# A change to a kernel

A Trainium2 kernel in raw Bass. Each change is traced through the code before it is run; then its result is given, and at the end why.

## The inputs

From the reference program:

~~~python
D_MODEL = 1024
BATCH = 1
SEQ = 512
DEPTH = 2
GRID_W = 64
CTX_LEN = 256
N_EVEN = (DEPTH + 1) // 2
N_ODD = DEPTH // 2
EPS = 1e-6
ML_HEADS = 4
ML_DK = 64
ML_DV = 128
ML_CHUNK = 64
SC_WIDTH = D_MODEL // 2
CONV_K = 3
HYB_SIZES = (ML_HEADS * ML_DK, ML_HEADS * ML_DK, ML_HEADS * ML_DV, ML_HEADS * ML_DV, 4 * ML_HEADS, SC_WIDTH, SC_WIDTH, SC_WIDTH)
HYB_IN = sum(HYB_SIZES)
HYB_OUT = ML_HEADS * ML_DV + SC_WIDTH
ATT_HEADS = 16
KV_HEADS = 4
HEAD_DIM = 64
ATT_IN = (ATT_HEADS + 2 * KV_HEADS) * HEAD_DIM
Q_BLOCK = 128
ROPE_THETA = 10000.0
MLP_HIDDEN = 4 * D_MODEL
D_MIX = D_MODEL
D_POOL = D_MIX // 2
D_SGU = D_MIX // 2
POOL_WINDOWS = (2, 4, 8, 16)
N_POOL_GROUPS = len(POOL_WINDOWS)
POOL_GROUP_DIM = D_POOL // N_POOL_GROUPS
CHUNK = 128
SGU_HEADS = 4
SGU_HEAD_DIM = D_SGU // SGU_HEADS
D_IN = D_POOL + 2 * D_SGU
D_FF = 2816
CONV_WIDTH = 3
N_MOD = 6
DEEPNORM_ALPHA = (2.0 * DEPTH) ** 0.25
DEEPNORM_BETA = (8.0 * DEPTH) ** -0.25
LN_EPS = 1e-5
def setup_inputs(seed=0):
    out = dict(first_inputs(seed))
    for name, value in second_inputs(seed + 1).items():
        if name != "x":
            out[name + "_2"] = value
    return out
def setup_inputs(seed=0):
    import zlib
    import numpy as np
    out = dict(_drawn_inputs(seed))
    spreads = {}
    factors = {'mlstm_norm_g': 4.865, 'q_norm_g': 8.0, 'k_norm_g': 8.0}
    for name, (base, spread) in spreads.items():
        noise = np.random.default_rng([zlib.crc32(name.encode()), seed]).standard_normal(out[name].shape)
        drawn = base * np.exp(spread * noise) if base else spread * noise
        out[name] = __import__('jax').numpy.asarray(drawn.astype(out[name].dtype))
    for name, factor in factors.items():
        out[name] = (out[name] * factor).astype(out[name].dtype)
    return out
~~~

## The kernel

This version passes the check below. Parts that the changes do not touch are left out, as marked.

~~~python
from contextlib import ExitStack
import numpy as np
import concourse.bass as bass
from concourse import mybir
ALU = mybir.AluOpType
ACT = mybir.ActivationFunctionType
AX = mybir.AxisListType
F32 = mybir.dt.float32
F32R = mybir.dt.float32r
P = 128
D = 1024
KD = D // P
# ... lines 13 to 54 left out
class At:
    def __init__(self, c, i=None, s=0):
        self.c, self.i, self.s = c, i, s
    def __add__(self, n):
        return At(self.c + n, self.i, self.s)
    def __mod__(self, n):
        assert self.i is None or self.s % n == 0
        return self.c % n
    def __floordiv__(self, n):
        assert self.i is None or self.s % n == 0
        return At(self.c // n, self.i, self.s // n)
    def times(self, n):
        return At(self.c * n, self.i, self.s * n)
    def value(self):
        return self.c if self.i is None else self.i * self.s + self.c
    def positive(self):
        assert self.i is None or self.c > 0, "a loop's first wait would be for nothing"
        return self.c > 0
def wait(eng, sem, at):
    if not isinstance(at, At):
        at = At(at)
    if at.positive():
        eng.wait_ge(sem, at.value())
def build(nc, xin, cvec, wstream, adaw, firstw, vecs_d, consts_d, rope_d, poolw_d, sguw_d, rows_d, out):
    ctx = ExitStack()
    with ctx:
# ... lines 81 to 86 left out
        Wraw = sb("Wraw", [P, 4, D], where=ws)
        ws.close()
        Wlo = sb("Wlo", [P, 4, D], F32R)
# ... lines 90 to 221 left out
        w_hi, w_lo, tile_done = map(sem, ("w_hi", "w_lo", "tile_done"))
# ... lines 223 to 260 left out
        FULL, LAT = (0, NT), (NC, NT)
# ... lines 262 to 278 left out
        FIRST_AT = (8, 10, 0, 2, 4, 6)
        def mod_row(i):
            return G[i % 2][0:2, 0:2 * P]
        def kept_row(i, u):
            at = 2 * P * (i % 3) + P * u
            return rows[1 + i // 3][0:2, at:at + P]
        def mod_col(i):
            return (B6[:, 0:8], B6[:, 512:520], G[1][:, 512:520])[i // 2][:, 4 * (i % 2):4 * (i % 2) + 4]
        F_PART = ((0, NC), (NC, NT))
        F_NORM = ((0, 1, S_N1), (1, 0, S_N2))
        def f_bank(p):
            return B4[:, NC:2 * NC] if p == 0 else B4[:, 2 * NC:2 * NC + NX]
        def f_cols(p):
            return B6[:, 0:2] if p == 0 else B6[:, NX:NX + 4]
        def f_small(p):
            return RCOL[:, 0:2] if p == 0 else RCOL[:, 2:6]
        def turned_values(l, t):
            return B6[:, 0:NX] if l == 0 else (B6, B4)[t % 2][:, NX:2 * NX]
        def e_cols(p):
            return B4[:, 0:8] if p == 0 else B6[:, 512:520]
        def e_tile(t, u):
            return G[t % 2][:, NC:NT] if u < 2 else (B4, B6)[u - 2][:, 0:NX]
        def blk(i):
            return slice(P * i, P * (i + 1))
        def place(bank, k, parts_=slice(0, P)):
            at = 512 * (k // 3) + (DV + 1) * (k % 3)
            return bank[parts_, at:at + DV + 1]
        def unit(t):
            return t + 4 if 9 <= t < 21 else t - 12 if 21 <= t < 25 else t
        def conv(j):
            return [x[:, j % 2, :] for x in (mixc if j < 2 else mixb)]
        H_M0, H_M1 = 0, 32
        def h_s(l):
            return 64 + NF * l
        block = ctx.enter_context(nc.Block())
        @block.sync
        def _(sp):
            sp.dma_start(VEC[:, :], vecs_d).then_inc(small_in, 16)
            def first(i):
                n = FIRST_AT[i]
                sp.dma_start(FIRST[:, n:n + 2, :], firstw[:, n:n + 2, :]).then_inc(first_in[i], 16)
            first(0)
            first(1)
            for v in range(2):
                sp.dma_start(CB[:, v, :], cvec[v]).then_inc(c_in, 16)
            for v in range(2):
                sp.dma_start(X[:, 4 * v:4 * v + 4, :], xin[:, 4 * v:4 * v + 4, :]).then_inc(x_in[v], 16)
            sp.dma_start(CON[:, :], consts_d).then_inc(const_in, 16)
# ... lines 327 to 333 stand in the diff
            def stream(a, b):
                n = (b - a) // 4
                if n > 1:
                    with sp.Fori(0, n) as i:
                        for j in range(4):
                            load(At(a + j, i, 4))
                for u in range(a + (4 * n if n > 1 else 0), b):
                    load(At(u))
            for u in range(4):
                load(At(u))
            for u in range(4, N_HYB + 3):
                load(At(u))
            sp.wait_ge(pv_done, 2 * MH)
            sp.dma_start(X[:, 0:4, :], xin[:, 0:4, :]).then_inc(x_back[0], 16)
            for u in range(N_HYB + 3, T_HOUT + 6):
                load(At(u))
            sp.wait_ge(src_ready, 8 * S_MIX + 8)
            sp.dma_start(X[:, 4:8, :], xin[:, 4:8, :]).then_inc(x_back[1], 16)
            stream(T_HOUT + 6, T_ATT + 4)
            sp.wait_ge(tile_free[1], T_ATT // 2)
            sp.dma_start(ROPE[:, :, :], rope_d).then_inc(late_in, 16)
            stream(T_ATT + 4, T_S)
            for l in range(2):
                t0 = T_S + l * N_S
                stream(t0, t0 + 6)
                sp.wait_ge(src_ready, 8 * s_set(l, 0) + 8)
                sp.dma_start(POW[:, :, :], poolw_d[l]).then_inc(late_in, 16)
                sp.dma_start(SW[:, :, :], sguw_d[l]).then_inc(late_in, 16)
                sp.dma_start(ROW[:, :, :], rows_d[l]).then_inc(late_in, 16)
                stream(t0 + 6, t0 + N_S)
            for p in range(2):
                for k in range(KD):
                    sp.wait_ge(ln_x_ready, KD * p + k + 1)
                    sp.dma_start(out[:, k, cols(p)], X[:, k, NC + 256 * p:NC + 256 * (p + 1)]).then_inc(out_dma, 16)
            sp.wait_ge(out_dma, 2 * 16 * KD)
        @block.gpsimd
        def _(pool):
            def load(n):
                wait(pool, ada_used, n + -(N_FIRST + 1))
                pool.dma_start(Araw[:, n % 2, :], adaw[bass.ds(n.value(), 1), :, :].rearrange("a p n -> p (a n)")
                               if n.i is not None else adaw[n.c]).then_inc(ada_raw[n % 2], 16)
            for n in range(2):
                load(At(N_FIRST + n))
            with pool.Fori(0, (2 * ADA - N_FIRST - 2) // 2) as i:
                for j in range(2):
                    load(At(N_FIRST + 2 + j, i, 2))
            pool.wait_ge(cb_free, 1)
            pool.dma_start(CB[:, 0, :], cvec[2]).then_inc(c2_in, 16)
# ... lines 382 to 385 left out
        def _(pe):
            def product(t, src, rng, kt=KD, from_group=False):
                wait(pe, w_lo, t + 1)
# ... lines 389 to 398 left out
                last.then_inc(tile_done, 1)
            def first_products(t, src, rng, sem, at, kt=KD, between=None, order=None):
                lag = 3 if rng == FULL else 4
                for n in range(kt + lag):
                    if between is not None:
                        between(n)
                    for e, nth in ((0, n), (1, n - lag)):
# ... lines 406 to 410 left out
                        if nth == 0:
                            wait(pe, w_lo, u + 1)
# ... lines 413 to 422 left out
                        if nth == kt - 1:
                            last.then_inc(tile_done, 1)
# ... lines 425 to 488 left out
            def edge_end(e, t0, src, kt):
                for p in range(2):
                    for j in range(4):
                        t = At(t0 + j)
                        if p == 0:
                            wait(pe, w_lo, t + 1)
# ... lines 495 to 498 left out
                        elif j >= 2:
# ... lines 500 to 502 left out
                        last.then_inc((e_a_done, tile_done)[p], 1)
# ... lines 504 to 507 left out
            def edge_start(e, t0, src, sset):
                for p, lag in ((0, A_LAG), (1, B_LAG if e else B_LAG0)):
                    for n in range(KD + lag[3]):
# ... lines 511 to 514 left out
                        for u in range(4):
# ... lines 516 to 519 left out
                            if k == 0:
                                if p == 0:
                                    wait(pe, w_lo, t + 1)
                                    if u < 2:
                                        pe.wait_ge(e_a_used, 4 * e + 3 + u)
                                elif u < 2:
# ... lines 526 to 532 left out
                            if p == 1 and k == KD - 1:
                                last.then_inc(tile_done, 1)
# ... lines 535 to 555 left out
            def full_end(f, t0, src):
                for p in range(2):
                    for j in range(2):
                        t = At(t0 + j)
                        if p == 0:
                            wait(pe, w_lo, t + 1)
# ... lines 562 to 566 left out
                        last.then_inc((f_a_done, tile_done)[p], 1)
                        if p == 1 and j == 0:
                            full_spread(f, 0)
            def full_start(f, t0, src):
                for p in range(2):
                    for k in range(KD):
# ... lines 573 to 576 left out
                        for u in range(2):
                            t = At(t0 + u)
                            if k == 0 and p == 0:
                                wait(pe, w_lo, t + 1)
# ... lines 581 to 588 left out
                            if p == 1 and k == KD - 1:
                                last.then_inc(tile_done, 1)
# ... lines 591 to 597 left out
            def mlp(t0, h, hid, rng, sset, h0_, edge):
                src = tiles(h) if rng == FULL else latent(h)
                hsrc = tiles(hid) if rng == FULL else latent(hid)
                def chunk(i, c0):
# ... lines 602 to 604 left out
                    elif c0 == 0:
# ... lines 606 to 612 left out
                    split = rng == FULL and c0 == n - 1
                    for m in range(2, KD - 2 if split else KD):
                        product(At(u0 + CH + m, i, 2 * CH), hsrc, rng)
                    if split:
# ... lines 617 to 785 left out
            for t in range(N_ATT):
# ... lines 787 to 789 left out
                elif t > 1:
# ... lines 791 to 873 left out
            for l in range(2):
# ... lines 875 to 898 left out
                    for i in range(4):
                        last = pe.transpose(turned_values(l, t)[:, i * P:(i + 1) * P], T[:, n % 2, i * P:(i + 1) * P],
                                            ident)
                    last.then_inc(v_turned, 1)
                for t in range(N_MIX):
                    if t == 0 and l == 0:
                        first_products(At(t0), src, LAT, src_ready, At(8 * s_set(l, 0)))
                    elif t == 0:
                        edge_start(2, t0, src, s_set(l, 0))
                        turn_values(0)
                        turn_values(1)
                    elif t > 1 and l == 0 or t > 3:
                        product(At(t0 + t), src, LAT, from_group=l == 1 and t < 6)
                    if l == 0 and 1 <= t < 5:
                        turn_values(t - 1)
                    if l == 1 and t == 4:
                        turn_values(2)
                        turn_values(3)
                    if t in POOL_SLOT:
                        pool_product(POOL_SLOT.index(t))
                    if t >= 8:
                        gate_product(t - 8)
                src = latent(ms)
                first_products(At(t0 + N_MIX), src, LAT, src_ready, At(8 * s_set(l, 1)), order=SOUT_K)
                for m in range(2, 4):
                    product(At(t0 + N_MIX + m), src, LAT)
                edge_end(1 + 2 * l, t0 + N_MIX + 4, src, KD)
                t1 = t0 + N_MIX + N_OUT
                src, hsrc = latent(hs), latent(hid2)
                for c0, n_up in ((0, CH), (1, CH), (2, NF - 2 * CH)):
                    t = t1 + 24 * c0
                    if c0 == 0:
                        edge_start(1 + 2 * l, t, src, s_set(l, 2))
                    else:
                        first_products(At(t), src, LAT, src_ready, At(8 * s_set(l, 2)))
                    for j in range(4 if c0 == 0 else 2, 2 * n_up):
                        product(At(t + j), src, LAT, from_group=c0 == 0 and j < 6)
                    t += 2 * n_up
                    first_products(At(t), hsrc, LAT, hid_ready, At(h_s(l) + 8 * c0), kt=n_up)
                    for m in range(2, 4 if c0 == 2 else KD):
                        product(At(t + m), hsrc, LAT, kt=n_up)
                    if c0 == 2:
                        edge_end(2 + 2 * l, t + 4, hsrc, n_up)
                if l == 1:
                    edge_stats(4, 1)
                    edge_spread(4, 1)
        @block.scalar
        def _(act):
# ... lines 947 to 952 stand in the diff
                    split_hi(t + 2)
                wait(act, tile_done, t + 1)
            def keep_row(i):
                act.wait_ge(row_done, i + 1)
                for u in range(2):
                    last = act.activation(kept_row(i, u), mod_row(i)[:, P * u:P * (u + 1)], ACT.Copy)
                last.then_inc(row_kept, 1)
            def first_square(k):
                if k > 2:
                    act.wait_ge(acc_used, k - 2)
                act.activation((RS if k == 0 else SQ[:, k % 2, :])[:, 0:NT], X[:, k, :], ACT.Square).then_inc(sq_ready, 1)
            def first_deviation():
                act.wait_ge(col_done, 1)
                act.activation(RCOL[:, 0:TT], B4[:, 0:TT], ACT.Sqrt, scale=1.0 / D,
                               bias=VEC[:, VEC_AT["eps"]:VEC_AT["eps"] + 1]).then_inc(std_ready, 1)
            def first_upper(k):
                act.wait_ge(nt_ready, k + 1)
                act.wait_ge(shift_ready, k // 4 + 1)
                for a, b in parts(FULL):
                    v = 1 if a == 0 else 0
                    last = act.activation(h0[0][:, k, a:b], T[:, k % 2, a:b], ACT.Identity, bias=MOD[:, 0, v, k:k + 1])
                last.then_inc(nhi_ready, 1)
            def full_square(f, k, p=None):
                a, b = FULL if p is None else F_PART[p]
                if p == 0:
                    act.wait_ge(f_a_used, 2 * f + k - 5)
                used = k - 2 if k < 6 or p == 0 else 4 if k == 6 else 5
                if k > 2:
                    act.wait_ge(f_acc, 9 * f + used)
                dst = RS if k == 0 else SQ[:, k % 2, :]
                act.activation(dst[:, a:b], X[:, k, a:b], ACT.Square).then_inc(f_sq, 1)
            def full_edge(f, t0):
                par, which, _ = F_NORM[f]
                dst = (h1, h2)[f]
                def std(p):
                    act.wait_ge(f_col, 2 * f + p + 1)
                    act.activation(f_small(p), f_cols(p), ACT.Sqrt, scale=1.0 / D,
                                   bias=VEC[:, VEC_AT["eps"]:VEC_AT["eps"] + 1]).then_inc(f_std, 1)
                def upper(p, k):
                    a, b = F_PART[p]
                    act.wait_ge(f_t, 16 * f + 8 * p + k + 1)
                    act.activation(dst[0][:, k, a:b], T[:, k % 2, a:b], ACT.Identity,
                                   bias=MOD[:, par, 1 - p, which * 24 + k:which * 24 + k + 1]).then_inc(f_hi, 1)
                for m in range(6):
                    split_hi(At(t0 + m + 2))
                    if m:
                        freed(act, At(t0 + m - 1))
                        full_square(f, m - 1)
                split_hi(At(t0 + 8))
                freed(act, At(t0 + 5))
                full_square(f, 5)
                split_hi(At(t0 + 9))
# ... lines 1005 to 1011 left out
                split_hi(At(t0 + 10))
# ... lines 1013 to 1019 left out
            def mlp(t0, hid, rng, h0_, after, edge=None):
                a0, b0 = rng
                off = 0 if rng == FULL else NC
                def chunk(i, c0, last=False):
                    for j in range(CH):
# ... lines 1025 to 1028 left out
                        evac(t, split=not (c0 == 0 and j < (1 if rng == FULL else 2)))
# ... lines 1030 to 1036 left out
                    for m in range(KD):
                        split_hi(At(t0 + 16 * c0 + CH + m + 2, i, 16))
# ... lines 1039 to 1057 left out
            def edge(e, t0, upper):
# ... lines 1059 to 1074 left out
                for m in range(4):
                    split_hi(At(t0 + m - 2))
# ... lines 1077 to 1079 left out
                split_hi(At(t0 + 2))
                freed(act, At(t0 - 1))
                edge_square(e, None, 3)
                split_hi(At(t0 + 3))
# ... lines 1084 to 1104 left out
                split_hi(At(t0 + 4))
                upper(0, 0)
                upper(0, 1)
                split_hi(At(t0 + 5))
# ... lines 1109 to 1112 left out
                split_hi(At(t0 + 6))
                upper(0, 4)
                split_hi(At(t0 + 7))
# ... lines 1116 to 1165 left out
            split_hi(At(0))
            first_upper(1)
            split_hi(At(1))
# ... lines 1169 to 1223 left out
            for t in range(N_HYB):
# ... lines 1225 to 1231 left out
                evac(At(t))
# ... lines 1233 to 1245 left out
                elif t < 3:
                    act.activation(HQ[:, t - 1, :], g, ACT.Copy).then_inc(tile_free[t % 2], 1)
                elif t < 5:
                    act.activation(HK[:, t - 3, :], g, ACT.Copy).then_inc(tile_free[t % 2], 1)
                elif t < 9:
# ... lines 1251 to 1253 left out
                elif t < 17 and t % 2 == 1:
# ... lines 1255 to 1257 left out
                elif t >= 21:
# ... lines 1259 to 1280 left out
            act.wait_ge(tile_done, N_HYB)
# ... lines 1282 to 1289 left out
            for t in range(N_ATT):
                evac(At(T_ATT + t), split=t > 0)
# ... lines 1292 to 1301 left out
                else:
# ... lines 1303 to 1306 left out
                    elif n < 4:
# ... lines 1308 to 1334 left out
                    act.wait_ge(at_done, 3 * n + 2 + e % 2)
                act.activation(PR[:, e % 4, :], SB[e % 3][:, 0:NT], ACT.Exp, bias=NM[:, e:e + 1],
                               scale=QR[:, e:e + 1], accum_out=ZS[:, e:e + 1]).then_inc(aexp_done, 1)
            def keep_sums(j):
                act.wait_ge(az_done, j + 1)
                if j == 0:
                    act.wait_ge(qk_ready, 10)
                wait(act, apv_used, j)
                act.activation(RZ, B6[:, 0:NX], ACT.Copy).then_inc(az_used, 1)
            def attended_upper(j):
                act.wait_ge(apv_used, j + 1)
                act.activation(ao[0][:, j, :], AO, ACT.Copy).then_inc(ao_hi_ready, 1)
            weigh(0)
            weigh(1)
            for n in range(2 * AH):
                if n % 2 == 0:
                    wait(act, apv_done, n // 2 - 1)
                for part in range(2):
                    act.wait_ge(at_done, 3 * n + part + 1)
                    act.activation(PT[:, n // 2 % 2, 4 * part:4 * part + 4, n % 2, :],
                                   turned_at(n, part).rearrange("p (i t) -> p i t", t=P),
                                   ACT.Copy).then_inc(at_used_act, 1)
                if n + 1 < 2 * AH:
                    weigh(2 * n + 2)
                    weigh(2 * n + 3)
                if n % 4 == 0 and n > 0:
                    keep_sums(n // 4 - 1)
                if n % 4 == 2 and n > 4:
                    attended_upper(n // 4 - 1)
            keep_sums(7)
            attended_upper(7)
            edge(0, T_AOUT + 4, rms_upper)
            def enter(k):
                if k == 0:
                    act.wait_ge(mods, 4)
                act.activation(T[:, k % 2, 0:NX], X[:, k, NC:NT], ACT.Identity, scale=GAIN[:, 0, 0, 0, k:k + 1],
                               bias=MOD[:, 0, 0, k:k + 1]).then_inc(ln_f_ready, 1)
                act.activation(hs[0][:, k, :], X[:, k, NC:NT], ACT.Identity, scale=GAIN[:, 0, 0, 0, k:k + 1],
                               bias=MOD[:, 0, 0, k:k + 1]).then_inc(ln_hi_ready, 1)
            mlp(T_MLP1, hid1, LAT, H_M1, enter, edge=0)
            for l in range(2):
                t0 = T_S + l * N_S
                def pooled_upper(g):
                    act.wait_ge(pool_done, 4 * l + g + 1)
                    pscale = VEC_AT["pool_scale"] + 4 * l + g
                    act.activation(ms[0][:, g, :], B6[:, 512 * (g % 2):512 * (g % 2) + NX], ACT.Copy,
                                   scale=VEC[:, pscale:pscale + 1]).then_inc(mix_hi, 1)
                def gated_upper(h):
# ... lines 1383 to 1389 stand in the diff
                        n = 4 * l + t
                        wait(act, v_turned, n - 1)
                        act.activation(T[:, n % 2, 0:NX], g, ACT.Gelu_apprx_tanh).then_inc(free, 1)
                    elif t < 8:
                        act.activation(PA[:, t - 4, PAD:PAD + NX], g, ACT.Copy).then_inc(free, 1)
                    else:
                        act.activation(UG[:, t - 8, :], g, ACT.Gelu_apprx_tanh).then_inc(free, 1)
                    if t == 5:
                        act.wait_ge(v_var, l + 1)
                        act.activation(small[:, 24:28], small[:, 16:24].rearrange("p (c s) -> p c s", s=2)[:, :, 1],
                                       ACT.Sqrt, bias=VEC[:, VEC_AT["ln_eps"]:VEC_AT["ln_eps"] + 1]).then_inc(v_std, 1)
                    if t in POOL_SLOT:
# ... lines 1402 to 1407 stand in the diff
                gated_upper(3)
                edge(1 + 2 * l, t0 + N_MIX + 4, ln_upper(1 + 2 * l))
                t1 = t0 + N_MIX + N_OUT
                for c0, n_up in ((0, CH), (1, CH), (2, NF - 2 * CH)):
# ... lines 1412 to 1422 stand in the diff
                            split_hi(t + 3)
                        freed(act, t + 1)
                        act.activation(hid2[0][:, j, :], SQ[:, j % 2, 0:NX], ACT.Copy).then_inc(ffhi, 1)
                    t = t1 + 24 * c0 + 2 * n_up
                    if c0 < 2:
                        for m in range(KD):
                            split_hi(At(t + m + 2))
                edge(2 + 2 * l, t + 4, ln_upper(2) if l == 0 else ln_out)
        @block.vector
        def _(dve):
            links = [0]
            def link(ins):
                links[0] += 1
                ins.then_inc(vlink, 1)
                dve.wait_ge(vlink, links[0])
            def split_lo(t):
                wait(dve, w_hi, t + 1)
                dve.tensor_tensor(Wlo[:, t % 4, :], Wraw[:, t % 4, :], Whi[:, t % 4, :].bitcast(F32),
                                  ALU.subtract).then_inc(w_lo, 1)
            def evac(t, split=True):
                if split:
                    split_lo(t + 2)
                wait(dve, tile_done, t + 1)
            def ada(n, col, par, vectors):
                wait(dve, ada_raw[n % 2], (n // 2 + (1 - N_FIRST // 2)).times(16))
                for v in range(vectors):
                    o = MRAW[:, par, v, col.c:col.c + 1] if col.i is None else MRAW[:, par, v, bass.ds(col.value(), 1)]
                    if v + 1 < vectors:
                        wait(dve, ada_used, n + -N_FIRST)
                    products = Araw[:, n % 2, :] if v + 1 == vectors else Junk[:, :]
                    last = dve.scalar_tensor_tensor(out=products, in0=Araw[:, n % 2, :], scalar=1.0, in1=CB[:, v, :],
                                                    op0=ALU.mult, op1=ALU.mult, accum_out=o)
                last.then_inc(ada_used, 1)
            def vec(name, n=0, w=1):
                return VEC[:, VEC_AT[name] + n:VEC_AT[name] + n + w]
            def add_bias(layer, par, vectors, a, b):
                for v in range(vectors):
                    link(dve.tensor_tensor(MOD[:, par, v, a:b], MRAW[:, par, v, a:b], vec("ada_b", ADA * layer + a, b - a),
                                           ALU.add))
            def gains(layer, par, which, vectors):
                for v in range(vectors):
                    link(dve.scalar_tensor_tensor(out=GAIN[:, par, which, v, :],
                                                  in0=MOD[:, par, v, 24 * which + 8:24 * which + 16], scalar=1.0,
                                                  in1=vec(("norm1_g", "norm2_g")[which], 8 * layer, 8),
                                                  op0=ALU.add, op1=ALU.mult))
            def first_add(k):
                dve.wait_ge(sq_ready, k + 1)
                if k == 0:
                    return
                wait(dve, acc_used, k - 1)
                dve.tensor_tensor(RS[:, :], RS[:, :], SQ[:, k % 2, :], ALU.add).then_inc(acc_used, 1)
            def first_shift(k):
# ... lines 1475 to 1496 left out
            def add_residual(t, m, rng, par, gate):
                evac(t)
# ... lines 1499 to 1504 left out
            def full_edge(f, t0, gate, before, more):
# ... lines 1506 to 1514 left out
                def residual(j, p):
# ... lines 1516 to 1519 left out
                    else:
                        wait(dve, tile_done, t + 1)
# ... lines 1522 to 1551 left out
                split_lo(At(t0 + 8))
# ... lines 1553 to 1555 left out
                split_lo(At(t0 + 9))
# ... lines 1557 to 1575 left out
                split_lo(At(t0 + 10))
# ... lines 1577 to 1582 left out
            def mlp(t0, hid, rng, h0_, par, ada_layer, ada_par, vectors, before, after):
                a0, b0 = rng
                off = 0 if rng == FULL else NC
                def chunk(i, c0, last=False):
# ... lines 1587 to 1604 left out
                    for j in range(CH):
                        t = At(t0 + 16 * c0 + j, i, 16)
                        hn = At(h0_ + CH * c0 + j, i, CH)
                        if c0 > 0 or j >= (1 if rng == FULL else 2):
                            split_lo(t + 2)
# ... lines 1610 to 1634 left out
            def edge(e, t0, gate, middle, shift, lower):
# ... lines 1636 to 1653 left out
                def residual(j, p):
# ... lines 1655 to 1659 left out
                    else:
                        wait(dve, tile_done, t + 1)
# ... lines 1662 to 1682 left out
                for m in range(4):
                    split_lo(At(t0 + m - 2))
                    middle(m)
                    t = At(t0 + m - 4)
                    wait(dve, tile_done, t + 1)
# ... lines 1688 to 1691 left out
                split_lo(At(t0 + 2))
                residual(0, 0)
                add(None, 3)
                split_lo(At(t0 + 3))
# ... lines 1696 to 1729 left out
                split_lo(At(t0 + 4))
# ... lines 1731 to 1738 left out
                split_lo(At(t0 + 5))
# ... lines 1740 to 1745 left out
                split_lo(At(t0 + 6))
# ... lines 1747 to 1749 left out
                split_lo(At(t0 + 7))
# ... lines 1751 to 1821 left out
            split_lo(At(0))
            first_shift(2)
            first_lower(1)
            split_lo(At(1))
# ... lines 1826 to 1962 left out
            for t in range(N_HYB):
                split_lo(At(t + 2))
# ... lines 1965 to 1987 left out
                if 9 <= t < 17 and t % 2 == 0:
                    j = (t - 9) // 2
                    freed(dve, At(t - 1))
                    dve.wait_ge(tile_done, t + 1)
# ... lines 1992 to 2003 left out
                if 17 <= t < 21:
                    j = t - 17
                    dve.wait_ge(tile_done, t + 1)
# ... lines 2007 to 2094 left out
            for t in range(N_ATT):
                if t:
                    split_lo(At(T_ATT + t + 2))
# ... lines 2098 to 2176 left out
                                  ALU.subtract).then_inc(src_ready, 1)
                dve.tensor_scalar(X[:, k, NC:NT], X[:, k, NC:NT], ALPHA, None, ALU.mult)
            def enter_mods(m):
                if m == 1:
                    dve.wait_ge(ada_used, 2 * ADA + 16 - N_FIRST)
                    add_bias(2, 0, 1, 0, 16)
                    link(dve.tensor_scalar(GAIN[:, 0, 0, 0, :], MOD[:, 0, 0, 8:16], 1.0, None, ALU.add))
                    dve.sem_inc(mods, 1)
            mlp(T_MLP1, hid1, LAT, H_M1, 1, 2, 0, 1, enter_mods, enter)
            dve.wait_ge(ada_used, 3 * ADA - N_FIRST)
            add_bias(2, 0, 1, 16, ADA)
            link(dve.tensor_scalar(GAIN[:, 0, 0, 1, :], MOD[:, 0, 0, 32:40], 1.0, None, ALU.add))
            for l in range(2):
                t0 = T_S + l * N_S
                def pool_tokens(g, w):
                    freed(dve, At(t0 + 4 + g))
                    src_ = PA[:, g, :]
                    for e in range(g + 1):
                        link(dve.tensor_tensor(PS[:, e % 2, PAD:], src_[:, PAD:], src_[:, PAD - 2 ** e:PAD + NX - 2 ** e],
                                               ALU.add))
                        src_ = PS[:, e % 2, :]
                    if g > 1:
                        dve.wait_ge(pool_done, 4 * l + g - 1)
                    po = POS[g % 2]
                    link(dve.scalar_tensor_tensor(out=po, in0=src_[:, PAD:], scalar=1.0 / w, in1=PA[:, g, PAD:],
                                                  op0=ALU.mult, op1=ALU.subtract))
                    link(dve.tensor_tensor(small[:, 0:16], src_[:, PAD:PAD + 16], CON[:, C_RC + 16 * g:C_RC + 16 * (g + 1)],
                                           ALU.mult))
                    dve.tensor_tensor(po[:, 0:16], small[:, 0:16], PA[:, g, PAD:PAD + 16], ALU.subtract).then_inc(pooled, 1)
                def pooled_lower(g):
                    dve.wait_ge(mix_hi, 4 * l + g + 1)
                    dve.scalar_tensor_tensor(out=ms[1][:, g, :], in0=B6[:, 512 * (g % 2):512 * (g % 2) + NX],
                                             scalar=vec("pool_scale", 4 * l + g), in1=ms[0][:, g, :].bitcast(F32),
                                             op0=ALU.mult, op1=ALU.subtract).then_inc(src_ready, 1)
                def gate(h):
                    dve.wait_ge(gated_ps, 4 * l + h + 1)
                    freed(dve, At(t0 + 8 + h))
                    if h == 2:
                        dve.wait_ge(src_ready, 8 * s_set(l, 1) + 3)
                    if h == 3:
                        dve.wait_ge(src_ready, 8 * s_set(l, 1) + 5)
                    bias = ROW[:, 2, h * P:(h + 1) * P].unsqueeze(1).broadcast_to([P, 4, P])
                    link(dve.tensor_tensor(T[:, h % 2, 0:NX].rearrange("p (c t) -> p c t", t=P),
                                           B4[:, 512 * (h % 2):512 * (h % 2) + NX].rearrange("p (c t) -> p c t", t=P),
                                           bias, ALU.add))
                    dve.tensor_tensor(T[:, h % 2, 0:NX], T[:, h % 2, 0:NX], UG[:, h, :], ALU.mult).then_inc(gated_ready, 1)
                def gate_lower(h):
                    dve.wait_ge(gate_hi, 4 * l + h + 1)
# ... lines 2225 to 2232 stand in the diff
                        dve.memset(PS[:, :, 0:PAD], 0.0)
                    if 1 <= t < 5:
                        n = 4 * l + t - 1
                        dve.wait_ge(v_turned, n + 1)
                        dve.tensor_copy(VT[:, :, (t - 1) * P:t * P],
                                        turned_values(l, t - 1).rearrange("p (i c) -> p i c", c=P)).then_inc(
                                            v_turn_used, 1)
                    if t == 4:
                        dve.wait_ge(v_turn_used, 4 * l + 4)
                        for c in range(4):
                            link(dve.bn_stats(SQ[:, 0, 8 * c:8 * c + 6], VT[:, c, :]))
                            last = dve.bn_aggr(small[:, 16 + 2 * c:18 + 2 * c], SQ[:, 0, 8 * c:8 * c + 6])
                        last.then_inc(v_var, 1)
                    if t == 5:
                        dve.wait_ge(late_in, 16 + 48 * (l + 1))
                        for h in range(SGH):
                            last = dve.tensor_tensor(SW[:, h, :], SW[:, h, :], tri, ALU.mult)
                        last.then_inc(tri_ready, 1)
                        pool_tokens(0, POOL_W[0])
                        pool_tokens(1, POOL_W[1])
                    if 6 <= t < 8:
                        if t == 6:
                            dve.wait_ge(v_std, l + 1)
                            link(dve.reciprocal(small[:, 28:32], small[:, 24:28]))
                        for c in (2 * t - 12, 2 * t - 11):
                            link(dve.tensor_scalar(VT[:, c, :], VT[:, c, :], small[:, 16 + 2 * c:17 + 2 * c],
                                                   small[:, 28 + c:29 + c], ALU.subtract, ALU.mult))
                            link(dve.tensor_tensor(VT[:, c, :], VT[:, c, :], ROW[:, 0, :], ALU.mult))
                            link(dve.tensor_tensor(VT[:, c, :], VT[:, c, :], ROW[:, 1, :], ALU.add))
                        if t == 7:
                            dve.sem_inc(v_normed, 1)
                    if t == 8:
                        pooled_lower(0)
                        pool_tokens(2, POOL_W[2])
                    if t == 9:
                        pooled_lower(1)
                        gate(0)
                        pool_tokens(3, POOL_W[3])
                    if t == 10:
                        gate(1)
                        gate_lower(0)
                        pooled_lower(2)
                    if t == 11:
                        gate(2)
                        gate_lower(1)
                        pooled_lower(3)
                gate(3)
                gate_lower(2)
                gate_lower(3)
                def mixed_middle(m):
                    if l == 1 and m < 4:
                        dve.wait_ge(x_up, 8 + m + 1)
                    if m == 5:
                        if l == 1:
                            dve.wait_ge(x_up, 16)
                        fold_norm(2 * l, "ln1_g", "ln1_b", l, l, 1)
                edge(1 + 2 * l, t0 + N_MIX + 4, lambda m: MOD[:, l, 0, 16 + m:17 + m], mixed_middle, ln_shift(1 + 2 * l),
                     ln_lower(1 + 2 * l))
                t1 = t0 + N_MIX + N_OUT
                dve.wait_ge(tile_done, t1)
                link(dve.memset(GP[:, :, 0:2], 0.0))
                def more(n, count):
                    if l == 0:
                        for e in range(count):
                            ada(At(3 * ADA + n + e), At(n + e), 1, 1)
                for c0, n_up in ((0, CH), (1, CH), (2, NF - 2 * CH)):
# ... lines 2299 to 2305 stand in the diff
                        else:
                            more(32 + 2 * j, 2)
                        freed(dve, t)
                        def col(base):
                            n = base + 8 * c0 + j
                            return VEC[:, n:n + 1]
                        cw = VEC_AT["ff_conv_w"] + 3 * NF * l
                        cb = VEC_AT["ff_conv_b"] + NF * l
                        y = CV[:, j % 2, :]
                        dve.tensor_scalar(y, GP[:, j % 2, 2:2 + NX], col(cw + 2 * NF), col(cb), ALU.mult,
                                          ALU.add).then_inc(ffconv0, 1)
                        dve.wait_ge(ffconv0, fn + 1)
                        dve.scalar_tensor_tensor(out=y, in0=GP[:, j % 2, 1:1 + NX], scalar=col(cw + NF), in1=y,
                                                 op0=ALU.mult, op1=ALU.add).then_inc(ffconv, 1)
# ... lines 2320 to 2325 stand in the diff
                        wait(dve, tile_done, t + 2)
                        g = G[(t + 1) % 2]
                        dve.tensor_tensor(SQ[:, j % 2, 0:NX], T[:, j % 2, 0:NX],
                                          e_tile(t + 1, 2 * j + 1) if c0 == 0 and j < 2 else ps(g, NC, NT),
                                          ALU.mult).then_inc(tile_free[(t + 1) % 2], 1)
                        dve.wait_ge(ffhi, fn + 1)
                        dve.tensor_tensor(hid2[1][:, j, :], SQ[:, j % 2, 0:NX], hid2[0][:, j, :].bitcast(F32),
                                          ALU.subtract).then_inc(hid_ready, 1)
                    t2 = t1 + 24 * c0 + 2 * n_up
                    if c0 < 2:
                        for m in range(KD):
                            t = At(t2 + m)
                            split_lo(t + 2)
                            if c0 == 0:
                                dve.wait_ge(x_up, 16 * l + m + 1)
                            wait(dve, tile_done, t + 1)
                            dve.scalar_tensor_tensor(out=X[:, m, NC:NT], in0=ps(G[t % 2], NC, NT),
                                                     scalar=MOD[:, l, 0, 40 + m:41 + m], in1=X[:, m, NC:NT],
                                                     op0=ALU.mult, op1=ALU.add).then_inc(tile_free[t % 2], 1)
                            more(16 * c0 + 8 + m, 1)
                def down_middle(m):
                    if m < 4:
                        more(44 + m, 1)
                    if m == 5:
                        if l == 0:
                            dve.wait_ge(ada_used, 4 * ADA - N_FIRST)
                            fold(1)
                            fold_norm(1, "ln2_g", "ln2_b", 0, 1, 0)
                        else:
                            fold_norm(3, "ln2_g", "ln2_b", 1, None, 0)
                edge(2 + 2 * l, t2 + 4, lambda m: MOD[:, l, 0, 40 + m:41 + m], down_middle, ln_shift(2 + 2 * l),
                     ln_lower(2) if l == 0 else lambda p, k: None)
def pack(x):
    f = lambda a: np.ascontiguousarray(np.asarray(a), dtype=np.float32)
    cols = lambda a: f(a).reshape(-1, P).T
    xin = np.concatenate([f(x["ctx"])[0], f(x["x"])[0]], 0)
    xin = f(xin.T.reshape(KD, P, NT).transpose(1, 0, 2))
    def units(w, kt=KD):
        w = f(w)
        if w.shape[0] < KD * P:
            w = np.concatenate([w, np.zeros((KD * P - w.shape[0], w.shape[1]), np.float32)], 0)
        return w.reshape(KD, P, -1, P).transpose(2, 1, 0, 3).reshape(-1, P, KD * P)
    def mlp(w1, w2):
        out = []
        for c in range(HID // D):
            out += [units(w1[:, c * D:(c + 1) * D]), units(w2[c * D:(c + 1) * D])]
        return out
    w = f(x["hyb_w_in"])[0]
    at = np.cumsum([0, 256, 256, 512, 512, 16, 512, 512, 512])
    q, k, v, o, g, gb, gc, u = [w[:, a:b] for a, b in zip(at[:-1], at[1:])]
    gates = np.zeros((D, P), np.float32)
    for n, c in enumerate((0, 64, 32, 96)):
        gates[:, c:c + 4] = g[:, 4 * n:4 * n + 4]
    ws = [units(gates), units(q), units(k), units(v), units(o),
          np.stack([units(gc), units(u)], 1).reshape(-1, P, D), units(gb)]
    rows = np.concatenate([np.arange(0, 3 * P), np.arange(4 * P, D), np.arange(3 * P, 4 * P)])
# ... lines 2382 to 2460 left out
~~~

## The check

Each version is built for the chip and then run in the instruction-level simulator with its race detector on. The run must end, and the outputs must be finite and agree with the reference within bounds. A version can fail by a data race, a semaphore race, a deadlock, NaN or inf, wrong values, a read of memory that it has not written, or a refusal by the build. The simulator fills memory that was never written with NaN and refuses most reads of bytes that still belong to an earlier tile.

## Change 1, to the kernel above

~~~diff
--- before.py
+++ after.py
@@ -327,7 +327,7 @@
             for i in range(2, N_FIRST // 2):
                 first(i)
             def load(t):
-                wait(sp, tile_done, t + -3)
+                wait(sp, w_lo, t + -3)
                 s = t % 4
                 sp.dma_start(Wraw[:, s, :], wstream[bass.ds(t.value(), 1), :, :].rearrange("a p n -> p (a n)")
                              if t.i is not None else wstream[unit(t.c)]).then_inc(w_raw[s], 16)
@@ -947,6 +947,7 @@
             def split_hi(t):
                 wait(act, w_raw[t % 4], (t // 4 + 1).times(16))
                 wait(act, tile_done, t + -3)
+                wait(act, tile_done, t + -3)
                 act.activation(Whi[:, t % 4, :], Wraw[:, t % 4, :], ACT.Copy).then_inc(w_hi, 1)
             def evac(t, split=True):
                 if split:
@@ -1383,7 +1384,7 @@
                     act.wait_ge(gated_ready, 4 * l + h + 1)
                     act.activation(ms[0][:, 4 + h, :], T[:, h % 2, 0:NX], ACT.Copy).then_inc(gate_hi, 1)
                 for t in range(N_MIX):
-                    evac(At(t0 + t), split=l == 0 or t > 1)
+                    evac(At(t0 + t), split=l == 0 or t > 2)
                     g = e_tile(t0 + t, t) if l == 1 and t < 4 else ps(G[(t0 + t) % 2], NC, NT)
                     free = tile_free[(t0 + t) % 2]
                     if t < 4:
@@ -1402,6 +1403,8 @@
                         pooled_upper(POOL_SLOT.index(t))
                     if t >= 10:
                         gated_upper(t - 10)
+                    if l == 1 and t == 1:
+                        split_hi(At(t0 + 4))
                     if l == 1 and 1 <= t < 9:
                         update_x(t - 1)
                 gated_upper(2)
@@ -1412,11 +1415,13 @@
                     for j in range(n_up):
                         t = At(t1 + 24 * c0 + 2 * j)
                         fn = NF * l + 8 * c0 + j
-                        evac(t, split=c0 > 0 or j > 0)
+                        evac(t, split=c0 > 0 or j > 1)
                         g = e_tile(t, 2 * j) if c0 == 0 and j < 2 else ps(G[t % 2], NC, NT)
                         act.activation(GP[:, j % 2, 2:2 + NX], g, ACT.Copy).then_inc(tile_free[t % 2], 1)
                         if c0 == 0:
                             update_x(j)
+                            if j == 0:
+                                split_hi(t + 4)
                         wait(act, ffconv, 2 * fn + 2)
                         act.activation(T[:, j % 2, 0:NX], CV[:, j % 2, :], ACT.Gelu_apprx_tanh).then_inc(ffgelu, 1)
                         if c0 > 0 or j > 0:
@@ -2225,8 +2230,10 @@
                     dve.tensor_tensor(ms[1][:, 4 + h, :], T[:, h % 2, 0:NX], ms[0][:, 4 + h, :].bitcast(F32),
                                       ALU.subtract).then_inc(src_ready, 1)
                 for t in range(N_MIX):
-                    if l == 0 or t > 1:
+                    if l == 0 or t > 2:
                         split_lo(At(t0 + t + 2))
+                    elif t == 1:
+                        split_lo(At(t0 + 4))
                     if t == 0:
                         dve.wait_ge(src_ready, 8 * s_set(l, 0) + 8)
                         dve.memset(PA[:, :, 0:PAD], 0.0)
@@ -2299,7 +2306,7 @@
                     for j in range(n_up):
                         t = At(t1 + 24 * c0 + 2 * j)
                         fn = NF * l + 8 * c0 + j
-                        if c0 > 0 or j > 0:
+                        if c0 > 0 or j > 1:
                             split_lo(t + 2)
                         if c0 < 2:
                             more(16 * c0 + j, 1)
@@ -2320,6 +2327,8 @@
                         dve.wait_ge(ffconv, 2 * fn + 1)
                         dve.scalar_tensor_tensor(out=y, in0=GP[:, j % 2, 0:NX], scalar=col(cw), in1=y,
                                                  op0=ALU.mult, op1=ALU.add).then_inc(ffconv, 1)
+                        if c0 == 0 and j == 0:
+                            split_lo(t + 4)
                         if c0 > 0 or j > 0:
                             split_lo(t + 3)
                         dve.wait_ge(ffgelu, fn + 1)
~~~

### Trace

1. The diff, hunk by hunk.
 - SP `load(t)`: the wait before the DMA into `Wraw[:, t % 4, :]` goes from `tile_done` to `w_lo`, at the same value t-3.
 - ACT `split_hi`: the wait `tile_done` at t-3 is written twice.
 - ACT mixer loop, l = 1: `evac` splits only for t > 2, and `split_hi(At(t0 + 4))` is added at t = 1. Touches `Whi` and `w_hi`.
 - ACT feed-forward loop, c0 = 0: `evac` splits from j = 2, and `split_hi(t + 4)` is added at j = 0 after `update_x(0)`.
 - DVE mixer loop: the `split_lo` guard becomes t > 2, with `split_lo(At(t0 + 4))` at t = 1 (l = 1). Touches `Wlo` and `w_lo`.
 - DVE feed-forward loop: `split_lo(t + 2)` from j > 1 for c0 = 0, and `split_lo(t + 4)` at j = 0 after the last convolution tap.

2. The new load wait, first against the visible readers of `Wraw`. `split_hi(t)` reads `Wraw[:, t % 4, :]` and increments `w_hi`. `split_lo(t)` waits `w_hi` at t+1, reads the same slot and increments `w_lo`. For t = 4 the load waits `w_lo` >= 1: `split_lo(0)` has finished, and it waited for `split_hi(0)`. For t = 7 the wait is `w_lo` >= 4, so `split_lo(3)` has finished. Under the name `Wraw`, both readers of slot t % 4 are done when the DMA starts. This half closes by `dve.tensor_tensor(Wlo..., Wraw..., Whi...).then_inc(w_lo, 1)`.

3. Is `Wraw` the only name for those bytes? The allocation reads `Wraw = sb("Wraw", [P, 4, D], where=ws)`, then `ws.close()`, then `Wlo = sb("Wlo", [P, 4, D], F32R)`. `Wraw` is placed in a separate context stack, the stack is closed at once, and the next allocation has the same shape and a 4-byte dtype. Closing the context deallocates the tensor, yet the kernel uses `Wraw` for its whole length. Its bytes are therefore free when `Wlo` is allocated.
 Size: 4 * 1024 * 4 = 16384 bytes per partition for each, so slot s of one covers slot s of the other when they start together. The lines that open `ws` are left out. Here the immediate close followed by an equal shape serves to give two dtypes to one buffer. `split_lo` is then an in-place subtract: Wraw slot minus Whi slot, written over the Wraw slot.

4. Do the old waits agree with that reading? Before the change `load(t)` waited for `tile_done` >= t-3, meaning that product t-4 had finished on the PE. A raw buffer read only by the two splits would need no such wait, but a buffer that later holds the low parts does. `split_hi(t)` also waits `tile_done` >= t-3, which protects `Whi`, and through `w_hi` it orders the DVE write of `Wlo` after product t-4. The DMA write into shared bytes comes ahead of both, so only the wait in `load` can protect the PE's reads from it.

5. First trip by hand with shared bytes.
 - `load(0)` to `load(3)` need no wait, since t-3 is at most 0 and `positive()` is false.
 - `split_hi(0)` and `split_lo(0)` follow, and `w_lo` reaches 1. Slot 0 of `Wlo` now holds the low part of tile 0.
 - The PE's product of tile 0 has `wait(pe, w_lo, u + 1)`, that is `w_lo` >= 1, and reads the low part after it.
 - SP's `load(4)` waits `w_lo` >= 4-3 = 1 and writes slot 0.
 The same increment releases the reader and the overwriter. The PE signals its last read by `last.then_inc(tile_done, 1)`, and `load(4)` no longer waits for that.

6. Could something else order `load(4)` after product 0? The SP lines before `load(4)` are DMAs of `VEC`, `FIRST`, `CB`, `X` and `CON`, and the loads 0 to 3. None has a wait on the PE. The `pv_done` wait comes only after load N_HYB + 2. `split_hi(4)` still waits `tile_done` >= 1, but that is after the DMA, on ACT. Nothing orders the pair.
 The lines of `product` that name its operands are left out. Its wait on `w_lo`, and the F32R low half that nothing else printed reads, make `Wlo` its operand.

7. Middle and last trips. At t = 40 the load waits `w_lo` >= 37, the increment of `split_lo(36)`, on which product 36 also waits. The look-ahead makes it wider: in a typical loop `evac(t)` splits t+2 before product t has been evacuated, so the overwrite of a slot can be issued about two products before its tile is multiplied. The streamed loops use the same `load`, so every tile from 4 to the end is exposed.

8. The doubled `tile_done` wait in `split_hi`: a second `wait_ge` on a monotone count that has already been met. It adds no effect, and closes.

9. Mixer, l = 1: is every tile still split once and in order? `edge` splits up to t0 + 3, because its own t0 is `t1 + 24 * 2 + 2 * n_up + 4` and its printed splits run to edge t0 + 7. The new split at t = 1 gives t0 + 4, t = 2 gives none, and t = 3 gives t0 + 5. Both engines keep the order. DVE at t = 1 waits `w_hi` at t0 + 5; ACT reaches that split after the t = 1 Gelu, whose `v_turned` wait is n - 1 = 4, met by layer 0's four turns. No cycle appears there.

10. Feed-forward, c0 = 0: tile t1 + 4 is split at j = 0, t1 + 5 at j = 1 by `split_hi(t + 3)`, and t1 + 6 at j = 2 by `evac`. DVE mirrors this. ACT reaches `split_hi(t1 + 4)` after `update_x(0)` and before its `ffconv` wait; DVE reaches `split_lo(t1 + 4)` after both `ffconv` increments and before its `ffgelu` wait. Neither split waits on something the other engine does later in the printed lines. `update_x` is left out, and its place before the split is unchanged relative to the `ffconv` wait.

11. Weighing. The moved splits keep count and order and show no cycle. The fault is the wait in `load`: a DMA writes `Wraw` slot t % 4, which is also `Wlo` slot t % 4, with nothing between it and the PE's read of tile t-4's low part. It is met at t = 4, the earliest reuse, and is unordered on every schedule. Wrong values would be the consequence, but the race detector meets the pair first. The forecast is a data race, resting on the shared allocation of step 3.

Verdict before the run: it fails with a data race (chance of passing: 7 in 100).

### Result

The version failed with a data race.

~~~text
RaceCondition: Single-core race (core 0)
READ(Wlo) without proper synchronization with prior op WRITE(Wraw) that updates w_raw0 to 32, but this READ only waited on w_raw0 >= 16. The prior op is SDMA packets on HWDGE queue of SP (qSPDynamicHW) engines 0,1,2,3,4,5,6,7,8,9,10,11,12,13,14,15 (#16 on engine 0).
Prior Instruction I-69 :  SP DMACopy wait:S[w_lo]>=1 out=[dt.float32@Wraw_set:[[4096, 128], [1, 1024]]] in=[dt.float32@wstream_dram_set+524288:[[1024, 128], [1, 1024]]] queue=qSPDynamicHW mode=Copy oob_is_err=True cce_op=AluOpType.bypass single_packet=False ant_dge_precooked=True  update:S[w_raw0]+=16
Current Instruction I-555 :  PE Matmult out=[dt.float32@G0_set+256:[[1024, 128], [1, 256]]] in=[dt.float32r@h0_hi_set:[[6144, 128], [1, 256]], dt.float32r@Wlo_set:[[4096, 128], [1, 128]]] start_tensor_calc=False stop_tensor_calc=False tile_size=(128, 128) tile_position=(0, 0) 
~~~

## Trying a fix

Steps 3 to 6 found this fault. I-69 is `load(4)`: offset 524288 is unit 4, its wait is `w_lo` >= 1, and it takes `w_raw0` to 32. I-555 reads `Wlo` slot 0, covered only to 16. The load needs `tile_done` again.

~~~diff
--- before.py
+++ after.py
@@ -328,5 +328,5 @@
                 first(i)
             def load(t):
-                wait(sp, w_lo, t + -3)
+                wait(sp, tile_done, t + -3)
                 s = t % 4
                 sp.dma_start(Wraw[:, s, :], wstream[bass.ds(t.value(), 1), :, :].rearrange("a p n -> p (a n)")
~~~

Load t again waits until product t-4 has finished reading the shared slot, and that product waited for both splits of its tile. The moved splits remain, once per tile and in order. At both new places ACT has already waited for `tile_done` beyond the load's threshold, so no cycle shows. The second `tile_done` wait is redundant. The left-out `update_x` and first races hidden behind this one remain the risk, a small one. Chance of passing: 93 in 100.

The patched version passed the check.

The run confirms that the restored `tile_done` wait removes the race and that no second fault shows; the patched version was not run on a chip. It cures the fault and gives up only the earlier refill. The forecast says "beyond the load's threshold" of both places; in the feed-forward loop ACT has waited `tile_done` >= t1 + 1, exactly the threshold of load t1 + 4. No hunk was tested alone.

## Why change 1 failed

A buffer may be refilled only after the last reader of its bytes under every name. The rule comes from the in-place layout: `Wlo` takes the bytes of `Wraw`, so the PE is the last reader. Before the change `wait(sp, tile_done, t + -3)` protected them. A chip would be exposed too: the Trainium skill's overview says that engines synchronize only through semaphores and that unsynchronized access to the same memory is a real hazard.

The trace in hindsight. Step 5 decided it and holds: at t = 4 the load and the product of tile 0 are released by the same `w_lo` increment. Step 3's inference of shared bytes rested on the left-out opening of `ws`, and step 6's on the left-out operands of the matmuls. The message shows that the two names share bytes and that a matmul reads `Wlo` there; it does not say whether that matmul stands in `product` or in `first_products`, whose operand lines are left out too, and both wait on `w_lo` in the same way. Step 9 leaves an assumption unsaid: "`edge` splits up to t0 + 3" needs the l = 1 mixer to follow an edge with those offsets. With that edge's t0 at `t2 + 4`, and t2 + 8 likely the next layer's start, edge t0 + 7 is mixer t0 + 3. Step 10's `update_x` stayed unseen; the patched version keeps both moved splits and passed.

To carry over. When a buffer's refill wait is moved to an earlier semaphore, list the readers under every name that shares its bytes: here the in-place low half, read by the PE, needed `tile_done`, not `w_lo`.
